# A change to a kernel

A Trainium2 kernel in raw Bass. Each change is traced through the code before it is run; then its result is given, and at the end why.

## The inputs

From the reference program:

~~~python
D_MODEL = 1024
BATCH = 1
SEQ = 512
DEPTH = 1
CTX_LEN = 256
GRID_W = 64
RET_W = D_MODEL // 2
RET_HEADS = 4
RET_HEAD_DIM = RET_W // RET_HEADS
FOURIER_W = D_MODEL - RET_W
FOURIER_GROUPS = 4
FOURIER_GROUP_DIM = FOURIER_W // FOURIER_GROUPS
MIX_W = RET_W + FOURIER_W
IN_W = 4 * RET_W + FOURIER_W
D_FF = ((8 * D_MODEL // 3 + 127) // 128) * 128
CONV_WIDTH = 3
CHUNK = 128
ROPE_BASE = 10000.0
NORM_EPS = 1e-6
N_MOD = 6
CONV_WIDTH_2 = D_MODEL // 2
CONV_KERNEL = 31
N_HEADS = 8
HEAD_DIM = 64
ATT_WIDTH = N_HEADS * HEAD_DIM
N_BRANCH = 2
D_FF_2 = -(-8 * D_MODEL // (3 * 256)) * 256
IN_COLS = 2 * CONV_WIDTH_2 + 3 * ATT_WIDTH + N_BRANCH * D_MODEL
Q_BLOCK = 128
EPS = 1e-6
_drawn_inputs = setup_inputs
def setup_inputs(seed=0):
    out = dict(first_inputs(seed))
    for name, value in second_inputs(seed + 1).items():
        if name != "x":
            out[name + "_2"] = value
    return out
def setup_inputs(seed=0):
    import zlib
    import numpy as np
    out = dict(_drawn_inputs(seed))
    spreads = {}
    factors = {'conv_b': 5.012,
     'pre_mix_g_2': 5.974,
     'post_mix_g_2': 6.766,
     'pre_ffn_g_2': 16.84,
     'post_ffn_g_2': 29.122,
     'conv_b_2': 8.0,
     'conv_ln_g_2': 29.369,
     'conv_ln_b_2': 28.141}
    for name, (base, spread) in spreads.items():
        noise = np.random.default_rng([zlib.crc32(name.encode()), seed]).standard_normal(out[name].shape)
        drawn = base * np.exp(spread * noise) if base else spread * noise
        out[name] = __import__('jax').numpy.asarray(drawn.astype(out[name].dtype))
    for name, factor in factors.items():
        out[name] = (out[name] * factor).astype(out[name].dtype)
    return out
~~~

## The kernel

This version passes the check below. Parts that the changes do not touch are left out, as marked.

~~~python
from contextlib import ExitStack
import numpy as np
import concourse.bass as bass
from concourse import mybir
P = 128
D, L, LC = 1024, 512, 256
KT = D // P
TT, TC = L // P, LC // P
HEADS, HD = 4, 128
RET = HEADS * HD
GROUPS = 4
FF = ((8 * D // 3 + 127) // 128) * 128
FT = FF // P
ROW = 64
NH2, HD2 = 8, 64
CW = 512
CT = CW // P
TAPS = 31
# ... lines 19 to 56 left out
def build(nc, weights, ada, x_t, ctx_t, vecs, rope, band, pos, csd, masks, out):
    F, R = mybir.dt.float32, mybir.dt.float32r
    ALU, ACT = mybir.AluOpType, mybir.ActivationFunctionType
    mult, add, sub = ALU.mult, ALU.add, ALU.subtract
    stack = ExitStack()
    with stack:
        KB = 1024
# ... lines 64 to 69 left out
        def over(name, shape, at, dt=F):
            return nc.alloc_sbuf_tensor_at(name, shape, dt, offset=int(at))
        xT = fix("xT", [P, KT, L])
        H0 = base[0]
        hH, hL = fix("hH", [P, KT, L], R), fix("hL", [P, KT, L], R)
# ... lines 75 to 78 left out
        ones = fix("ones", [P, P])
# ... lines 80 to 82 left out
        rstd = fix("rstd", [P, L])
        scratch = fix("scratch", [P, 2, L])
        ada_acc = fix("ada_acc", [P, 2, 256])
        mod0 = fix("mod0", [P, 16, 2])
        mod = fix("mod", [P, 2 * ADA_LATER])
        gm = fix("gm", [P, 2, KT])
# ... lines 89 to 93 left out
        U = base[0]
# ... lines 95 to 97 left out
        qH, qL = over("qH", [P, HEADS, L], U + 32 * KB, R), over("qL", [P, HEADS, L], U + 40 * KB, R)
        ktmp = over("ktmp", [P, 4, L], U + 32 * KB)
        tmp0 = over("tmp0", [P, 4, L], U + 32 * KB)
        kctmp = over("kctmp", [P, 2, 256], U + 40 * KB)
        sH, sL = over("sH", [P, 2, HEADS, P], U + 48 * KB, R), over("sL", [P, 2, HEADS, P], U + 52 * KB, R)
        hcH, hcL = over("hcH", [P, KT, LC], U + 56 * KB, R), over("hcL", [P, KT, LC], U + 64 * KB, R)
        qtmp = over("qtmp", [P, 4, L], U + 56 * KB)
        kcH, kcL = over("kcH", [P, TC, 2, 256], U + 72 * KB, R), over("kcL", [P, TC, 2, 256], U + 76 * KB, R)
        m0row = over("m0row", [2, 16 * P], U + 64 * KB)
# ... lines 107 to 112 stand in the diff
        csdH, csdL = over("csdH", [P, 256], U + 93.5 * KB, R), over("csdL", [P, 256], U + 94.5 * KB, R)
        decay = (over("decay0", [P, BAND], U + 56 * KB), over("decay1", [P, BAND], U + 96 * KB))
        sqacc = over("sqacc", [P, L], U + 99.5 * KB)
        xi = over("xi", [P, 2, L], U + 59.5 * KB)
        aF = over("aF", [P, 2, L], U + 63.5 * KB)
        aH, aL = over("aH", [P, 2, L], U + 67.5 * KB, R), over("aL", [P, 2, L], U + 71.5 * KB, R)
# ... lines 119 to 127 left out
        uT, cacc = over("uT", [P, CT, L], U), over("cacc", [P, CT, L], U + 8 * KB)
        q2H, q2L = over("q2H", [P, 4, L], U + 16 * KB, R), over("q2L", [P, 4, L], U + 24 * KB, R)
        k2H, k2L = over("k2H", [P, 4, L], U + 32 * KB, R), over("k2L", [P, 4, L], U + 40 * KB, R)
        v2H, v2L = over("v2H", [P, TT, CW], U + 48 * KB, R), over("v2L", [P, TT, CW], U + 56 * KB, R)
        gates = over("gates", [P, 16, L], U + 64 * KB)
        mgH, mgL = over("mgH", [P, KT, L], U + 64 * KB, R), over("mgL", [P, KT, L], U + 80 * KB, R)
        spH = (over("spH0", [P, 1280], H0, R), over("spH1", [P, 1280], U + 96 * KB, R))
        spL = (over("spL0", [P, 1280], H0 + 5 * KB, R), over("spL1", [P, 1280], U + 101 * KB, R))
        atH, atL = over("atH", [P, 2, L], H0 + 10 * KB, R), over("atL", [P, 2, L], H0 + 14 * KB, R)
        maskR = over("maskR", [P, 4, P], H0 + 18 * KB, R)
        sptmp = over("sptmp", [P, 2, L], H0 + 20 * KB)
# ... lines 139 to 145 stand in the diff
        class Sems:
            def __getattr__(self, name):
                if name not in sems:
# ... lines 149 to 154 left out
        def v(name, i, n=1):
            return vec[:, VAT[name] + i:VAT[name] + i + n]
# ... lines 157 to 163 left out
        class Chain:
            def __init__(self, eng, sem):
                self.eng, self.sem, self.n, self.extra = eng, sem, 0, None
            def link(self, ins):
                self.n += 1
                ins.then_inc(self.sem, 1)
                self.eng.wait_ge(self.sem, self.n if self.extra is None else self.extra + self.n)
# ... lines 171 to 176 left out
        def _(sp):
            sp.dma_start(vec[:, :], vecs).then_inc(s.vec_in, 16)
            sp.dma_start(ctxT[:, :, :], ctx_t).then_inc(s.ctx_in, 16)
            sp.dma_start(ident2[:, :], masks[0:2, 0, 0:2]).then_inc(s.ident2_in, 16)
            for i in range(ADA_FIRST):
                sp.dma_start(adaf[:, i, :], ada[i]).then_inc(adaf_in[i], 16)
                if i == 1:
                    for j in range(2):
                        half = slice(j * KT // 2, (j + 1) * KT // 2)
                        sp.dma_start(xT[:, half, :], x_t[:, half, :]).then_inc(s.x_in, 16)
# ... lines 187 to 234 left out
            for k in range(KT):
                sp.wait_ge(s.x_new, 3 * KT + k + 1)
                sp.dma_start(out[:, k, :], xT[:, k, :]).then_inc(s.out_done, 16)
            sp.wait_ge(s.out_done, 16 * KT)
        @block.gpsimd
        def _(pool):
            nc.gpsimd.memset(eps[:, :], EPS).then_inc(s.eps_ready, 1)
            nc.gpsimd.memset(ones[:, :], 1.0).then_inc(s.ones_ready, 1)
        @block.scalar
        def _(act):
            A = nc.scalar.activation
            own = Chain(act, s.act_own)
            def split_hi(c, slot, first=False):
# ... lines 248 to 250 left out
                A(WH[:, slot, :], raw[:, slot, :], ACT.Copy).then_inc(s.hi_done, 1)
            def norm_hi(m, tmp, hi, width, mul_s, done_s, shift):
                for k in range(KT):
                    act.wait_ge(mul_s, m * KT + k + 1)
                    A(hi[:, k, :], tmp[:, k % 4, 0:width], ACT.Identity, bias=shift(k)).then_inc(done_s, 1)
            def inverse_root(to, mean_of, scale, ready):
                own.link(A(to, mean_of, ACT.Ln, bias=eps[:, :], scale=scale))
                A(to, to, ACT.Exp, scale=-0.5).then_inc(ready, 1)
            def pin_ln_exp():
                act.preload_act_table_set("natural_log_exp_and_others")
            act.wait_ge(s.vec_in, 16)
            A(csil[:, :, 0], v("c", 0, KT), ACT.Silu).then_inc(s.csil_ready, 1)
            A(csil[:, :, 1], v("cc", 0, KT), ACT.Silu).then_inc(s.csil_ready, 1)
            A(csil2[:, :], v("c2", 0, KT), ACT.Silu).then_inc(s.csil_ready, 1)
# ... lines 265 to 290 stand in the diff
            act.wait_ge(s.lg_ready, 1)
            for d in range(2):
                for h in range(HEADS):
                    A(zeta[:, d, h, :], v("mpos", d * TC, TC), ACT.Exp,
                      scale=lg[:, 0, d * HEADS + h:d * HEADS + h + 1]).then_inc(s.zeta_exp, 1)
# ... lines 296 to 310 stand in the diff
                    act.wait_ge(summed, i - 1)
                A(tmp[0:64, i % 2, :], pb[64:128, :], ACT.Copy)
                A(tmp[64:128, i % 2, :], pb[0:64, :], ACT.Copy).then_inc(swapped, 1)
                act.wait_ge(summed, i + 1)
                A(dst[:, head, :], tmp[:, 2 + i % 2, :], ACT.Copy).then_inc(hi, 1)
            def states_hi(p):
                act.wait_ge(s.state_done, p + 1)
                A(sH[:, :, 2 * p:2 * p + 2, :],
                  bank[3][:, :].rearrange("p (d h e) -> p d h e", d=2, h=2), ACT.Copy).then_inc(s.state_hi, 1)
            for p in range(2):
# ... lines 321 to 325 left out
                for tt in range(TC):
# ... lines 327 to 329 left out
                    A(kcH[:, tt, :, :], kctmp[:, :, :], ACT.Copy).then_inc(s.kc_hi, 1)
                split_hi(2 * p + 2, 0)
                for n in range(2):
                    act.wait_ge(s.mm_done, done(2 * p + 1, n, 3))
                    A(vH[:, 2 * n:2 * n + 2, 256 * p:256 * p + 256],
                      bank[n][:, :].rearrange("p (t e) -> p t e", t=2), ACT.Copy).then_inc(s.v_hi, 1)
                act.wait_ge(s.mm_done, done(2 * p + 1, 2, 3))
                A(vcH[:, :, :], bank[2][:, :].rearrange("p (t e) -> p t e", t=2), ACT.Copy).then_inc(s.vc_hi, 1)
# ... lines 338 to 347 left out
            def token_decays(h):
                if h:
                    act.wait_ge(s.cross_read, h)
                A(xi[:, 0, :], posT[:, :], ACT.Exp, scale=lg[:, 0, h:h + 1]).then_inc(s.xi_ready, 1)
                A(xi[:, 1, :], posT[:, :], ACT.Exp, scale=lg[:, 1, HEADS + h:HEADS + h + 1],
                  bias=lg[:, 2, HEADS + h:HEADS + h + 1]).then_inc(s.xi_ready, 1)
            def o_square(h):
                act.wait_ge(s.o_sum, h + 1)
                A(scratch[:, 1, :], oT[:, h, :], ACT.Square).then_inc(s.osq_ready, 1)
# ... lines 357 to 387 left out
            for g in range(GROUPS + 1):
                for n in range(2):
# ... lines 390 to 395 left out
                    A(fcH[:, g % 2, 2 * n:2 * n + 2, :], bank[n][:, :].rearrange("p (t e) -> p t e", t=2),
                      ACT.Copy).then_inc(s.fc_hi, 1)
                if g:
                    act.wait_ge(s.mm_done, dft_done(g - 1))
                    A(mixH[:, 3 + g, :], bank[4 + (g - 1) % 2][:, :], ACT.Copy).then_inc(s.mix_hi, 1)
            split_hi(C_G, 0)
            for p in range(2):
                split_hi(C_G + p + 1, 1 - p)
                for n in range(2):
# ... lines 405 to 408 left out
                    A(scratch[:, i % 2, :], bank[n][:, :], ACT.Silu).then_inc(s.g_silu, 1)
                    act.wait_ge(s.g_mul, i + 1)
                    A(mixH[:, i, :], scratch[:, i % 2, :], ACT.Copy).then_inc(s.mix_hi, 1)
            def out_squares(m, n, done_at):
# ... lines 413 to 420 left out
                A(to, bank[n % 4][:, :], ACT.Square).then_inc(s.ysq_ready, 1)
            def out_root(m):
                act.wait_ge(s.ystat_done, m + 1)
# ... lines 424 to 431 left out
            def down_square(m, c0, skip):
                pin_ln_exp()
                for p in range(4):
                    for j in range(3):
                        if 3 * p + j != skip:
                            split_hi(c0 + 3 * p + j + 1, (3 * p + j + 1) % 2)
                    for n in range(2):
# ... lines 439 to 445 stand in the diff
            def next_norm(m):
                squares_of_x(m)
# ... lines 448 to 450 left out
                norm_hi(m, tmp1, hH, L, s.norm_mul, s.h_hi, lambda k: mod[:, at + k:at + k + 1])
# ... lines 452 to 455 left out
            with act.Fori(0, FT // 2) as i:
                for j in range(2):
                    for x, tmp in enumerate((tA, tB)):
# ... lines 459 to 461 left out
                        A(tmp[:, j, :], bank[2 * j + x][:, :], ACT.Identity, bias=vec[:, bass.ds(2 * i + b, 1)],
                          scale=vec[:, bass.ds(2 * i + w, 1)]).then_inc(s.conv_mid, 1)
                    split_hi(2 * i + (C_UP + j + 2), j)
                    act.wait_ge(s.bank_free, 4 * i + (B_UP + 2 * j + 1))
                    A(tA[:, j, :], tA[:, j, :], ACT.Silu).then_inc(s.ffn_silu, 1)
                    act.wait_ge(s.ffn_mul, 2 * i + j + 1)
                    A(GH[:, bass.ds(2 * i + j, 1), :], tB[:, j:j + 1, :], ACT.Copy).then_inc(s.ffn_hi, 1)
            down_square(1, C_DOWN, 0)
            next_norm(2)
            for i in range(4):
# ... lines 472 to 475 left out
                else:
                    act.wait_ge(s.h_lo, 3 * KT)
                A(scratch[:, i % 2, :], bank[2 * (i % 2) + 1][:, :], ACT.Sigmoid).then_inc(s.u_sig, 1)
            for c0, ready in ((C_K2, s.k2_hi), (C_V2, s.v2_hi), (C_Q2, s.q2_hi)):
                for i in range(4):
# ... lines 481 to 484 left out
                    if c0 == C_K2:
                        A(k2H[:, i, :], bank[i][:, :], ACT.Copy).then_inc(ready, 1)
                    elif c0 == C_V2:
                        A(v2H[:, 2 * n:2 * n + 2, 256 * (i // 2):256 * (i // 2) + 256],
                          bank[i][:, :].rearrange("p (t e) -> p t e", t=2), ACT.Copy).then_inc(ready, 1)
                    else:
                        A(q2H[:, i, :], bank[i][:, :], ACT.Copy, scale=HD2 ** -0.5).then_inc(ready, 1)
            for p in range(8):
                split_hi(C_GATES + p + 1, (p + 1) % 2)
                for n in range(2):
# ... lines 495 to 500 stand in the diff
            for i in range(4 * NH2 + 4):
                k = i - 4
                z, sp_, w = bank[Z_BANKS[i % 6]], sptmp[:, i % 2, 0:P * (i % 4 + 1)], P * (i % 4 + 1)
                if i < 4 * NH2:
# ... lines 505 to 515 left out
                if i < 4 * NH2:
                    act.wait_ge(s.sp_abs, i + 1)
                    A(sp_, sp_, ACT.Exp, scale=-1.0).then_inc(s.sp_exp, 1)
                if k >= 0:
                    act.wait_ge(s.at_exp, k + 1)
                    if k >= 2:
                        act.wait_ge(s.pv2_done, k - 1)
                    A(atH[:, k % 2, 0:w], atF[:, k % 2, 0:w], ACT.Copy).then_inc(s.at_hi, 1)
# ... lines 524 to 540 stand in the diff
                    act.wait_ge(s.mg_sum, n + 1)
                    A(mgH[:, n, :], scratch[:, 0, :], ACT.Copy).then_inc(s.mg_hi, 1)
            out_norm_square(2, C_O)
            next_norm(3)
            act.preload_act_table(ACT.Silu)
            with act.Fori(0, FT // 2) as i:
                for j in range(2):
                    split_hi(2 * i + (C_UP2 + j + 1), 1 - j)
                    act.wait_ge(s.mm_done, 32 * i + done(C_UP2 + j, 0, 2))
                    A(tA[:, j, :], bank[2 * j][:, :], ACT.Silu).then_inc(s.ffn2_silu, 1)
                    act.wait_ge(s.bank_free, 4 * i + (B_UP2 + 2 * j + 2))
                    A(GH[:, bass.ds(2 * i + j, 1), :], tB[:, j:j + 1, :], ACT.Copy).then_inc(s.ffn2_hi, 1)
            down_square(3, C_DOWN2, 11)
        @block.vector
        def _(dve):
            V = nc.vector
            TT_, TS, STT = V.tensor_tensor, V.tensor_scalar, V.scalar_tensor_tensor
            own = Chain(dve, s.dve_own)
            def split_lo(c, slot):
                dve.wait_ge(s.hi_done, c + 1)
                TT_(WL[:, slot, :], raw[:, slot, :], WH[:, slot, :], sub).then_inc(s.lo_done, 1)
# ... lines 562 to 578 left out
                    ada_half_job(a, slot, half, c_col)
            ada_next = [0]
            def ada_now():
# ... lines 582 to 593 stand in the diff
                        dve.wait_ge(hi_s, m * KT + q + 1)
                        STT(lo[:, q, :], tmp[:, q % 4, 0:width], shift(q), hi[:, q, :], add, sub).then_inc(lo_s, 1)
            dve.wait_ge(s.vec_in, 16)
# ... lines 597 to 602 stand in the diff
            TS(lg[:, 2, :], lg[:, 0, :], float(L + 1), None, mult).then_inc(s.lg_ready, 1)
            dve.wait_ge(s.csil_ready, 3)
            for i in range(FT // 2):
                own.link(V.tensor_copy(csil_up[:, i, :], csil[:, :, 0] if JOBS_UP + i < 16 else csil2[:, :]))
            dve.wait_ge(s.zeta_exp, 2 * HEADS)
            own.link(TS(zeta[:, :, :, :], zeta[:, :, :, :], HD ** -0.5, None, mult))
            dve.wait_ge(s.csd_hi, 1)
            TT_(csdL[:, :], csd_in[:, :], csdH[:, :], sub).then_inc(s.csd_lo, 1)
            split_lo(0, 0)
            dve.wait_ge(s.mod0_done, 4)
            for j in range(2):
                b3 = bank[4][:, 0:32].rearrange("p (n j) -> p n j", j=2)
# ... lines 615 to 628 stand in the diff
                    dve.wait_ge(s.rope_in, 16)
                dve.wait_ge(swapped, i + 1)
                TT_(tmp[:, 2 + i % 2, :], pb[:, :], ropeT[:, 0, :], mult)
                own.link(TT_(tmp[:, i % 2, :], tmp[:, i % 2, :], ropeT[:, 1, :], mult))
                TT_(tmp[:, 2 + i % 2, :], tmp[:, 2 + i % 2, :], tmp[:, i % 2, :], add).then_inc(summed, 1)
                dve.wait_ge(hi_s, i + 1)
                TT_(lo[:, head, :], tmp[:, 2 + i % 2, :], hi[:, head, :], sub).then_inc(lo_s, 1)
            def states_lo(p):
                dve.wait_ge(s.state_hi, p + 1)
                TT_(sL[:, :, 2 * p:2 * p + 2, :], bank[3][:, :].rearrange("p (d h e) -> p d h e", d=2, h=2),
                    sH[:, :, 2 * p:2 * p + 2, :], sub).then_inc(s.state_lo, 1)
            for p in range(2):
# ... lines 641 to 646 left out
                for tt in range(TC):
# ... lines 648 to 656 left out
                    TT_(kcL[:, tt, :, :], kctmp[:, :, :], kcH[:, tt, :, :], sub).then_inc(s.kc_lo, 1)
                ada_now()
                split_lo(2 * p + 2, 0)
                for n in range(2):
                    dve.wait_ge(s.v_hi, 2 * p + n + 1)
                    TT_(vL[:, 2 * n:2 * n + 2, 256 * p:256 * p + 256],
                        bank[n][:, :].rearrange("p (t e) -> p t e", t=2),
                        vH[:, 2 * n:2 * n + 2, 256 * p:256 * p + 256], sub).then_inc(s.v_lo, 1)
# ... lines 665 to 804 left out
            def modulation(summed, a, b, read):
                dve.wait_ge(s.ada_summed, summed)
                bias = v("b_ada", 16 + a, b - a) if b <= 32 else v("b_ada2", a - 32, b - a)
# ... lines 808 to 813 left out
            with dve.Fori(0, FT // 2) as i:
                own.enter(i, 2 * (2 + 3))
                for j in range(2):
# ... lines 817 to 825 left out
                    for x, (t, b, w) in enumerate(views):
                        STT(t[:, :, 0:ROW - 1], b[:, :, 1:ROW], vec[:, bass.ds(2 * i + w + 4 * FT, 1)],
                            t[:, :, 0:ROW - 1], mult, add).then_inc(s.bank_free, 1)
# ... lines 829 to 831 left out
                    TT_(tB[:, j, :], tA[:, j, :], tB[:, j, :], mult).then_inc(s.ffn_mul, 1)
# ... lines 833 to 842 left out
            for i in range(4):
                split_lo(C_U + i + 1, (i + 1) % 2)
                dve.wait_ge(s.u_sig, i + 1)
                TT_(uT[:, i, :], bank[2 * (i % 2)][:, :], scratch[:, i % 2, :], mult).then_inc(s.bank_free, 2)
# ... lines 847 to 850 left out
            conv_n = [0]
            def conv_taps(count):
                for _ in range(count):
                    o = conv_n[0]
                    if o == TAPS * CT:
                        return
                    conv_n[0] += 1
                    shift, k = divmod(o, CT)
                    w = v("cw2", (TAPS - 1 - shift) * CT + k)
                    if shift == 0:
                        dve.wait_ge(s.bank_free, B_K2)
                        TS(cacc[:, k, :], uT[:, k, :], w, v("cb2", k), mult, add).then_inc(s.conv_tap, 1)
                    else:
                        dve.wait_ge(s.conv_tap, o - 3)
                        STT(cacc[:, k, shift:L], uT[:, k, 0:L - shift], w, cacc[:, k, shift:L], mult, add)\
                            .then_inc(s.conv_tap, 1)
            for c0, ready in ((C_K2, s.k2_hi), (C_V2, s.v2_hi), (C_Q2, s.q2_hi)):
                for i in range(4):
# ... lines 869 to 875 stand in the diff
                    elif c0 == C_V2:
                        at = slice(256 * (i // 2), 256 * (i // 2) + 256)
                        ins = TT_(v2L[:, 2 * n:2 * n + 2, at], bank[i][:, :].rearrange("p (t e) -> p t e", t=2),
                                  v2H[:, 2 * n:2 * n + 2, at], sub)
                    else:
                        ins = STT(q2L[:, i, :], bank[i][:, :], HD2 ** -0.5, q2H[:, i, :], mult, sub)
# ... lines 882 to 888 stand in the diff
                    w = P * (k % 4 + 1)
                    dve.wait_ge(s.sp_ln, k + 1)
                    if k >= 2:
                        dve.wait_ge(s.sp_lo, k - 1)
                    STT(spF[:, k % 2, 0:w], bank[Z_BANKS[k % 6]][:, 0:w], 0.0, sptmp[:, k % 2, 0:w], ALU.max, add)\
# ... lines 894 to 903 left out
                if 0 <= i - 4 < 4 * NH2:
# ... lines 905 to 907 left out
                    TT_(atL[:, k % 2, 0:w], atF[:, k % 2, 0:w], atH[:, k % 2, 0:w], sub).then_inc(s.at_lo, 1)
                if i >= 9 and i % 4 == 1:
                    h = (i - 9) // 4
                    r = 64 * (h % 2)
                    dve.wait_ge(s.pv2_done, 4 * h + 4)
                    V.tensor_copy(q2H[r:r + 64, h // 2, :], bank[4 + h % 2][r:r + 64, :]).then_inc(s.o2_hi, 1)
# ... lines 914 to 929 stand in the diff
                    n = 2 * p + x
                    dve.wait_ge(s.mm_done, done(C_MERGE + p, x, 2))
                    if n:
                        dve.wait_ge(s.mg_lo, n)
                    TT_(scratch[:, 0, :], gates[:, n, :], bank[2 * x][:, :], mult)
                    TT_(scratch[:, 1, :], gates[:, 8 + n, :], bank[2 * x + 1][:, :], mult).then_inc(s.bank_free, 2)
                    dve.wait_ge(s.bank_free, B_MERGE + 2 * (n + 1))
                    TT_(scratch[:, 0, :], scratch[:, 0, :], scratch[:, 1, :], add).then_inc(s.mg_sum, 1)
                    dve.wait_ge(s.mg_hi, n + 1)
                    TT_(mgL[:, n, :], scratch[:, 0, :], mgH[:, n, :], sub).then_inc(s.mg_lo, 1)
            out_phase(2, C_O, B_O)
            with dve.Fori(0, FT // 2) as i:
                for j in range(2):
# ... lines 943 to 945 left out
                    TT_(tB[:, j, :], tA[:, j, :], bank[2 * j + 1][:, :], mult).then_inc(s.bank_free, 2)
# ... lines 947 to 951 left out
        def _(pe):
            mm = nc.tensor.matmul
# ... lines 954 to 961 left out
            def project(o, slot, n, src_h, src_l, ks, start=True, stop=True, ready=None):
                for x, (kb, k) in enumerate(ks):
                    if ready is not None:
                        pe.wait_ge(ready[0], ready[1] + k + 1)
# ... lines 966 to 970 left out
            def ada_sum(a, slot, col):
                pe.wait_ge(s.ada_read, 2 * a + 2)
                for j in range(2):
                    ins = mm(bank[7][:, col(j)], ada_acc[:, slot, P * j:P * j + P], ones[:, 0:1], start=True, stop=True,
                             skip_group_check=True)
                ins.then_inc(s.ada_summed, 1)
            def ada_now():
                a = ada_next[0] - 1
                ada_next[0] += 1
                if a < 0:
                    return
# ... lines 982 to 994 stand in the diff
                if q == 0:
                    pe.wait_ge(s.ident2_in, 16)
                for j in range(4):
                    t = 4 * q + j
                    ins = mm(bank[4][:, 2 * t:2 * t + 2], m0row[:, P * t:P * t + P], ident2[:, :], start=True,
                             stop=True, skip_group_check=True)
                ins.then_inc(s.mod0_done, 1)
            for c in range(ADA_FIRST):
                pe.wait_ge(adaf_in[c], 16)
                for k in range(KT):
# ... lines 1005 to 1013 stand in the diff
            have(0)
            for p in range(2):
                slot, c = 0, 2 * p
                have(c)
                for n in range(2):
                    if p:
                        pe.wait_ge(s.v_lo, n + 1)
                    project(bank[n][:, :], slot, n, hH, hL, ALL, ready=(s.h_lo, 0))\
# ... lines 1022 to 1035 left out
                for tt in range(TC):
# ... lines 1037 to 1042 left out
                    for k in range(KT):
                        pe.wait_ge(s.hc_lo, k + 1)
# ... lines 1045 to 1111 left out
            for p in range(2):
                have(C_F + p)
                for n in range(2):
# ... lines 1115 to 1118 left out
                    project(bank[2 + n][:, :], p, n, hH, hL, ALL).then_inc(s.mm_done, step(n, 2))
# ... lines 1120 to 1152 left out
            for p in range(2):
                have(C_G + p)
                for n in range(2):
# ... lines 1156 to 1159 left out
                    project(bank[n][:, :], p, n, hH, hL, ALL).then_inc(s.mm_done, step(n, 2))
                ada_now()
            def out_stat(m):
                pe.wait_ge(s.ysq_used, 6 * m + 6)
                mm(bank[4][:, :], ones[:, :], sqacc[:, :], start=True, stop=False)
                pe.wait_ge(s.ysq_ready, (m + 1) * KT)
# ... lines 1166 to 1172 stand in the diff
                pe.wait_ge(s.bank_free, t - 3)
            def out_phase(m, c0, free0, src_h, src_l, ready, jobs=0):
                for p in range(4):
# ... lines 1176 to 1189 left out
            def down_phase(m, c0, free0, ready):
                for p in range(4):
                    for j in range(3):
# ... lines 1193 to 1195 left out
                        for n in range(2):
# ... lines 1197 to 1199 left out
                            ins = project(bank[t % 4][:, :], c % 2, n, GH, GL, ks, j == 0, j == 2,
                                          ready=(ready, 0) if p == 0 and n == 0 else None)
# ... lines 1202 to 1214 left out
            with pe.Fori(0, FT // 2) as i:
                for j in range(2):
                    have(2 * i + (C_UP + j))
                    for x in range(2):
                        pe.wait_ge(s.bank_free, 4 * i + (B_UP + 2 * j + x - 3))
                        if j == 0 and x == 0:
                            project(bank[0][:, :], 0, 0, hH, hL, ALL, ready=(s.h_lo, KT)).then_inc(s.mm_done, 1)
                        else:
                            project(bank[2 * j + x][:, :], j, x, hH, hL, ALL).then_inc(s.mm_done, step(x, 2))
# ... lines 1224 to 1227 left out
            for i in range(4):
                have(C_U + i)
                for x in range(2):
                    free(B_U + 2 * i + x)
                    project(bank[2 * (i % 2) + x][:, :], i % 2, x, hH, hL, ALL,
                            ready=(s.h_lo, 2 * KT) if i == x == 0 else None).then_inc(s.mm_done, step(x, 2))
                a = JOBS_DOWN + 11 + i
                ada_sum(a, (a + 1) % 2, lambda jj: slice(2 * a + jj, 2 * a + jj + 1))
            for c0, free0 in ((C_K2, B_K2), (C_V2, B_V2), (C_Q2, B_Q2)):
                for i in range(4):
# ... lines 1238 to 1248 left out
                    else:
                        ins = project(bank[i][:, :], c % 2, n, hH, hL, ALL)
                    ins.then_inc(s.mm_done, step(n, 2))
            for i in range(16):
                if i % 2 == 0:
                    have(C_GATES + i // 2)
                if i < 4:
                    free(B_MERGE + i)
# ... lines 1257 to 1264 stand in the diff
                    j, w = 3 - x, P * (x + 1)
                    r = slice(64 * (h % 2), 64 * (h % 2) + 64)
# ... lines 1267 to 1287 left out
                if i >= 5:
# ... lines 1289 to 1291 left out
                    if x == 0 and h >= 2:
                        pe.wait_ge(s.o2_lo, h - 1)
                    hs = slice(P * (h // 2), P * (h // 2) + P)
# ... lines 1295 to 1310 stand in the diff
                have(C_MERGE + p)
                for x in range(2):
# ... lines 1313 to 1318 stand in the diff
            with pe.Fori(0, FT // 2) as i:
                for j in range(2):
                    have(2 * i + (C_UP2 + j))
                    for x in range(2):
                        pe.wait_ge(s.bank_free, 4 * i + (B_UP2 + 2 * j + x - 3))
                        project(bank[2 * j + x][:, :], j, x, hH, hL, ALL,
                                ready=(s.h_lo, 3 * KT) if j == x == 0 else None).then_inc(s.mm_done, step(x, 2))
# ... lines 1326 to 1329 left out
def col(i, width=P):
# ... lines 1331 to 1412 left out
~~~

## The check

Each version is built for the chip and then run in the instruction-level simulator with its race detector on. The run must end, and the outputs must be finite and agree with the reference within bounds. A version can fail by a data race, a semaphore race, a deadlock, NaN or inf, wrong values, a read of memory that it has not written, or a refusal by the build. The simulator fills memory that was never written with NaN and refuses most reads of bytes that still belong to an earlier tile.

## Change 1, to the kernel above

~~~diff
--- before.py
+++ after.py
@@ -107,6 +107,8 @@
         csd_in = over("csd_in", [P, 256], U + 72 * KB)
         ctxT = over("ctxT", [P, KT, LC], U + 76 * KB)
         vcH, vcL = over("vcH", [P, TC, 256], U + 80 * KB, R), over("vcL", [P, TC, 256], U + 82 * KB, R)
+        csqacc = over("csqacc", [P, LC], U + 96 * KB)
+        crstd = over("crstd", [P, LC], U + 97 * KB)
         ropeT = over("ropeT", [P, 2, L], U + 84 * KB)
         bandT = over("bandT", [P, BAND], U + 88 * KB)
         posT = over("posT", [P, L], U + 91.5 * KB)
@@ -139,7 +141,8 @@
         spF = over("spF", [P, 2, L], H0 + 24 * KB)
         atF = over("atF", [P, 2, L], H0 + 28 * KB)
         mask_in = over("mask_in", [P, 4, P], H0 + 28 * KB)
-        cH, cL = over("cH", [P, CT, L], H0, R), over("cL", [P, CT, L], H0 + 8 * KB, R)
+        lnsq = over("lnsq", [P, CT, L], U + 96 * KB)
+        cH, cL = over("cH", [P, CT, L], U, R), over("cL", [P, CT, L], U + 8 * KB, R)
         assert U + 106 * KB <= nc.sbuf_usable_end, (U, nc.sbuf_usable_end)
         bank = [stack.enter_context(nc.psum_tensor(f"bank{i}", [P, 512], F)) for i in range(8)]
         sems = {}
@@ -265,26 +268,27 @@
             pin_ln_exp()
             act.wait_ge(s.ctx_in, 16)
             for k in range(KT):
-                if k >= 2:
-                    act.wait_ge(s.csq_used, k - 1)
-                A(scratch[:, k % 2, 0:LC], ctxT[:, k, :], ACT.Square).then_inc(s.csq_ready, 1)
+                if k >= 3:
+                    act.wait_ge(s.csq_used, k - 2)
+                A(scratch[:, k % 2, 0:LC] if k else csqacc[:, :], ctxT[:, k, :], ACT.Square).then_inc(s.csq_ready, 1)
+            act.wait_ge(s.x_in, 32)
+            for k in range(KT):
+                if k == 1:
+                    act.wait_ge(s.csq_used, KT - 1)
+                if k >= 3:
+                    act.wait_ge(s.xsq0_used, k - 2)
+                A(scratch[:, k % 2, :] if k else sqacc[:, :], xT[:, k, :], ACT.Square).then_inc(s.xsq0_ready, 1)
             def squares_of_x(m):
                 for k in range(KT):
-                    if m == 0:
-                        act.wait_ge(s.x_in, 32)
-                        if k < 2:
-                            act.wait_ge(s.csq_used, KT)
+                    act.wait_ge(s.x_new, (m - 1) * KT + k + 1)
+                    if k < 2:
+                        act.wait_ge(s.ystat_done, m)
                     else:
-                        act.wait_ge(s.x_new, (m - 1) * KT + k + 1)
-                        if k < 2:
-                            act.wait_ge(s.ystat_done, m)
-                    if k >= 2:
-                        act.wait_ge(s.xsq_used, m * KT + k - 1)
+                        act.wait_ge(s.xsq_used, (m - 1) * KT + k - 1)
                     A(scratch[:, k % 2, :], xT[:, k, :], ACT.Square).then_inc(s.xsq_ready, 1)
-            squares_of_x(0)
-            act.wait_ge(s.csq_used, KT)
+            act.wait_ge(s.cstat_done, 1)
             act.wait_ge(s.eps_ready, 1)
-            inverse_root(rstd[:, 0:LC], bank[6][:, 0:LC], 1.0 / D, s.croot_ready)
+            inverse_root(crstd[:, :], bank[6][:, 0:LC], 1.0 / D, s.croot_ready)
             act.wait_ge(s.lg_abs, 1)
             own.link(A(lg[:, 1, :], lg[:, 1, :], ACT.Exp))
             A(lg[:, 1, :], lg[:, 1, :], ACT.Ln, bias=1.0).then_inc(s.lg_ln, 1)
@@ -296,15 +300,15 @@
             act.wait_ge(s.csd_in, 16)
             A(csdH[:, :], csd_in[:, :], ACT.Copy).then_inc(s.csd_hi, 1)
             split_hi(0, 0, True)
+            act.wait_ge(s.xstat_done, 1)
+            inverse_root(rstd[:, :], bank[5][:, :], 1.0 / D, s.xroot_ready)
             for q in range(4):
                 act.wait_ge(s.mod0_sum, 2 * q + 2)
                 A(m0row[:, 4 * P * q:4 * P * (q + 1)], bank[q][0:2, :], ACT.Copy).then_inc(s.mod0_row, 1)
             act.wait_ge(s.mod0_ready, 2)
+            norm_hi(0, tmp0, hH, L, s.norm_mul, s.h_hi, lambda k: mod0[:, k, 0:1])
             norm_hi(0, tmp0, hcH, LC, s.cnorm_mul, s.hc_hi, lambda k: mod0[:, k, 1:2])
-            act.wait_ge(s.cnorm_mul, KT)
-            act.wait_ge(s.xsq_used, KT)
-            inverse_root(rstd[:, :], bank[5][:, :], 1.0 / D, s.xroot_ready)
-            norm_hi(0, tmp0, hH, L, s.norm_mul, s.h_hi, lambda k: mod0[:, k, 0:1])
+            act.wait_ge(s.hc_lo, KT)
             def rope_tile(i, tmp, pb, dst, head, done, swapped, summed, hi):
                 act.wait_ge(s.mm_done, done)
                 if i >= 2:
@@ -439,7 +443,7 @@
                         out_squares(m, 2 * p + n, done(c0 + 3 * p + 2, n, 2))
                 out_root(m)
             def x_root(m):
-                act.wait_ge(s.xsq_used, (m + 1) * KT)
+                act.wait_ge(s.xsq_used, m * KT)
                 if m:
                     act.wait_ge(s.x_new, m * KT)
                 inverse_root(rstd[:, :], bank[5][:, :], 1.0 / D, s.xroot_ready)
@@ -495,6 +499,18 @@
                     i = 2 * p + n
                     act.wait_ge(s.mm_done, done(C_GATES + p, n, 2))
                     A(gates[:, i, :], bank[i % 4][:, :], ACT.Sigmoid).then_inc(s.gate_sig, 1)
+                if p == 6:
+                    for k in range(CT):
+                        act.wait_ge(s.ln_center, k + 1)
+                        A(lnsq[:, k, :], cacc[:, k, :], ACT.Square).then_inc(s.lnsq_ready, 1)
+            pin_ln_exp()
+            act.wait_ge(s.lnvar_done, 1)
+            inverse_root(rstd[:, :], bank[5][:, :], 1.0 / CW, s.lnroot_ready)
+            act.preload_act_table(ACT.Silu)
+            for k in range(CT):
+                act.wait_ge(s.ln_mul, k + 1)
+                own.link(A(cacc[:, k, :], cacc[:, k, :], ACT.Silu, scale=v("lng", k), bias=v("lnb", k)))
+                A(cH[:, k, :], cacc[:, k, :], ACT.Copy).then_inc(s.c_hi, 1)
             pin_ln_exp()
             act.wait_ge(s.mask_in, 16)
             A(maskR[:, :, :], mask_in[:, :, :], ACT.Copy).then_inc(s.mask_ready, 1)
@@ -524,17 +540,6 @@
                 if i < 4 * NH2:
                     act.wait_ge(s.sp_exp, i + 1)
                     A(sp_, sp_, ACT.Ln, bias=1.0).then_inc(s.sp_ln, 1)
-            for k in range(CT):
-                act.wait_ge(s.ln_center, k + 1)
-                if k >= 2:
-                    act.wait_ge(s.lnsq_used, k - 1)
-                A(scratch[:, k % 2, :], cacc[:, k, :], ACT.Square).then_inc(s.lnsq_ready, 1)
-            act.wait_ge(s.lnvar_done, 1)
-            inverse_root(rstd[:, :], bank[5][:, :], 1.0 / CW, s.lnroot_ready)
-            for k in range(CT):
-                act.wait_ge(s.ln_mul, k + 1)
-                own.link(A(cacc[:, k, :], cacc[:, k, :], ACT.Silu, scale=v("lng", k), bias=v("lnb", k)))
-                A(cH[:, k, :], cacc[:, k, :], ACT.Copy).then_inc(s.c_hi, 1)
             for p in range(4):
                 split_hi(C_MERGE + p + 1, (p + 1) % 2)
                 for n in (2 * p, 2 * p + 1):
@@ -582,12 +587,12 @@
                 a = ada_next[0]
                 ada_next[0] += 1
                 ada_job(a, a % 2, (lambda k: csil[:, k, 0:1]) if a < 16 else (lambda k: csil2[:, k:k + 1]), a < 2)
-            def norm_lo(m, tmp, src, width, hi, lo, shift, gain, mul_s, hi_s, lo_s):
+            def norm_lo(m, tmp, src, width, hi, lo, shift, gain, mul_s, hi_s, lo_s, root=rstd):
                 for k in range(KT + 2):
                     if k < KT:
                         if k >= 4:
                             dve.wait_ge(lo_s, m * KT + k - 3)
-                        STT(tmp[:, k % 4, 0:width], src[:, k, :], gain(k), rstd[:, 0:width], mult, mult)\
+                        STT(tmp[:, k % 4, 0:width], src[:, k, :], gain(k), root[:, 0:width], mult, mult)\
                             .then_inc(mul_s, 1)
                     if k >= 2:
                         q = k - 2
@@ -597,6 +602,12 @@
             dec = v("dec", 0, 2 * HEADS)
             STT(lg[:, 1, :], dec, -1.0, dec, mult, ALU.min).then_inc(s.lg_abs, 1)
             own.link(TS(lg[:, 0, :], dec, 0.0, None, ALU.min))
+            for acc, width, ready, used in ((csqacc, LC, s.csq_ready, s.csq_used), (sqacc, L, s.xsq0_ready, s.xsq0_used)):
+                for k in range(1, KT):
+                    dve.wait_ge(ready, k + 1)
+                    if k > 1:
+                        dve.wait_ge(used, k - 1)
+                    TT_(acc[:, :], acc[:, :], scratch[:, k % 2, 0:width], add).then_inc(used, 1)
             dve.wait_ge(s.lg_ln, 1)
             own.link(TT_(lg[:, 0, :], lg[:, 0, :], lg[:, 1, :], sub))
             TS(lg[:, 1, :], lg[:, 0, :], -1.0, None, mult)
@@ -615,14 +626,14 @@
                 own.link(TT_(mod0[:, :, j], b3[:, :, j], v("b_ada", 0, 16), add))
                 STT(gm[:, j, :], mod0[:, 8:16, j], 1.0, v("g0", 0, KT), add, mult).then_inc(s.mod0_ready, 1)
             dve.wait_ge(s.mod0_ready, 2)
-            dve.wait_ge(s.croot_ready, 1)
-            dve.wait_ge(s.xsq_used, KT)
-            norm_lo(0, tmp0, ctxT, LC, hcH, hcL, lambda k: mod0[:, k, 1:2], lambda k: gm[:, 1, k:k + 1],
-                    s.cnorm_mul, s.hc_hi, s.hc_lo)
-            dve.wait_ge(s.hc_lo, KT)
             dve.wait_ge(s.xroot_ready, 1)
             norm_lo(0, tmp0, xT, L, hH, hL, lambda k: mod0[:, k, 0:1], lambda k: gm[:, 0, k:k + 1],
                     s.norm_mul, s.h_hi, s.h_lo)
+            dve.wait_ge(s.h_lo, KT)
+            dve.wait_ge(s.croot_ready, 1)
+            norm_lo(0, tmp0, ctxT, LC, hcH, hcL, lambda k: mod0[:, k, 1:2], lambda k: gm[:, 1, k:k + 1],
+                    s.cnorm_mul, s.hc_hi, s.hc_lo, crstd)
+            dve.wait_ge(s.hc_lo, KT)
             def rope_tile(i, tmp, pb, hi, lo, head, done_at, swapped, summed, hi_s, lo_s):
                 dve.wait_ge(s.mm_done, done_at)
                 if i == 0:
@@ -869,7 +880,7 @@
                     c, n = c0 + i // 2, i % 2
                     if n == 0:
                         split_lo(c + 1, (c + 1) % 2)
-                        conv_taps(9)
+                        conv_taps(10)
                     dve.wait_ge(ready, i + 1)
                     if c0 == C_K2:
                         ins = TT_(k2L[:, i, :], bank[i][:, :], k2H[:, i, :], sub)
@@ -882,7 +893,19 @@
                     ins.then_inc(s.bank_free, 1)
             for p in range(8):
                 split_lo(C_GATES + p + 1, (p + 1) % 2)
-                conv_taps(9)
+                conv_taps(11)
+                if p == 6:
+                    assert conv_n[0] == TAPS * CT
+                    dve.wait_ge(s.lnsum_done, 1)
+                    own.link(TS(rstd[:, :], bank[6][:, :], 1.0 / CW, None, mult))
+                    for k in range(CT):
+                        TT_(cacc[:, k, :], cacc[:, k, :], rstd[:, :], sub).then_inc(s.ln_center, 1)
+            dve.wait_ge(s.lnroot_ready, 1)
+            for k in range(CT):
+                TT_(cacc[:, k, :], cacc[:, k, :], rstd[:, :], mult).then_inc(s.ln_mul, 1)
+            for k in range(CT):
+                dve.wait_ge(s.c_hi, k + 1)
+                TT_(cL[:, k, :], cacc[:, k, :], cH[:, k, :], sub).then_inc(s.c_lo, 1)
             for i in range(4 * NH2 + 6):
                 if 0 <= i - 1 < 4 * NH2:
                     k = i - 1
@@ -914,16 +937,6 @@
                     dve.wait_ge(s.o2_hi, h + 1)
                     TT_(q2L[r:r + 64, h // 2, :], bank[4 + h % 2][r:r + 64, :], q2H[r:r + 64, h // 2, :], sub)\
                         .then_inc(s.o2_lo, 1)
-            dve.wait_ge(s.lnsum_done, 1)
-            own.link(TS(rstd[:, :], bank[6][:, :], 1.0 / CW, None, mult))
-            for k in range(CT):
-                TT_(cacc[:, k, :], cacc[:, k, :], rstd[:, :], sub).then_inc(s.ln_center, 1)
-            dve.wait_ge(s.lnroot_ready, 1)
-            for k in range(CT):
-                TT_(cacc[:, k, :], cacc[:, k, :], rstd[:, :], mult).then_inc(s.ln_mul, 1)
-            for k in range(CT):
-                dve.wait_ge(s.c_hi, k + 1)
-                TT_(cL[:, k, :], cacc[:, k, :], cH[:, k, :], sub).then_inc(s.c_lo, 1)
             for p in range(4):
                 split_lo(C_MERGE + p + 1, (p + 1) % 2)
                 for x in range(2):
@@ -982,13 +995,7 @@
                 if a == 9:
                     pe.wait_ge(s.mod_read, 1)
                 ada_sum(a, a % 2, lambda j: slice(2 * a + j, 2 * a + j + 1))
-            def stat(b, src, width, ready, count, done_s, n, of, final):
-                pe.wait_ge(ready, count)
-                ins = mm(bank[b][:, 0:width], ones[:, :], src, start=(n == 0), stop=(n == of - 1))
-                ins.then_inc(final if n == of - 1 and final is not None else done_s, 1)
             pe.wait_ge(s.ones_ready, 1)
-            for k in range(KT):
-                stat(6, scratch[:, k % 2, 0:LC], LC, s.csq_ready, k + 1, s.csq_used, k, KT, None)
             pe.wait_ge(s.csil_ready, 2)
             def mod0_turn(q):
                 pe.wait_ge(s.mod0_row, q + 1)
@@ -1005,9 +1012,12 @@
                     ins = mm(bank[c // 2][0:2, 256 * (c % 2):256 * (c % 2) + 256], csil[:, k, :],
                              adaf[:, c, 256 * k:256 * k + 256], start=(k == 0), stop=(k == KT - 1))
                 ins.then_inc(s.mod0_sum, 1)
-                if c == 3:
-                    for k in range(KT):
-                        stat(5, scratch[:, k % 2, :], L, s.xsq_ready, k + 1, s.xsq_used, k, KT, None)
+                if c == 0:
+                    pe.wait_ge(s.csq_used, KT - 1)
+                    mm(bank[6][:, 0:LC], ones[:, :], csqacc[:, :], start=True, stop=True).then_inc(s.cstat_done, 1)
+                if c == 2:
+                    pe.wait_ge(s.xsq0_used, KT - 1)
+                    mm(bank[5][:, :], ones[:, :], sqacc[:, :], start=True, stop=True).then_inc(s.xstat_done, 1)
                 if c >= 3 and c % 2:
                     mod0_turn(c // 2 - 1)
             mod0_turn(3)
@@ -1166,7 +1176,7 @@
                 mm(bank[4][:, :], ones[:, :], scratch[:, 1, :], start=False, stop=True).then_inc(s.ystat_done, 1)
             def x_stats(m):
                 for k in range(KT):
-                    pe.wait_ge(s.xsq_ready, m * KT + k + 1)
+                    pe.wait_ge(s.xsq_ready, (m - 1) * KT + k + 1)
                     mm(bank[5][:, :], ones[:, :], scratch[:, k % 2, :], start=(k == 0), stop=(k == KT - 1))\
                         .then_inc(s.xsq_used, 1)
             def free(t):
@@ -1257,8 +1267,20 @@
                 else:
                     pe.wait_ge(s.gate_sig, i - 3)
                 project(bank[i % 4][:, :], (i // 2) % 2, i % 2, hH, hL, ALL).then_inc(s.mm_done, step(i % 2, 2))
+                if i == 12:
+                    pe.wait_ge(s.conv_tap, TAPS * CT)
+                    for k in range(CT):
+                        ins = mm(bank[6][:, :], ones[:, :], cacc[:, k, :], start=(k == 0), stop=(k == CT - 1))
+                    ins.then_inc(s.lnsum_done, 1)
+                if i == 14:
+                    for k in range(CT):
+                        pe.wait_ge(s.lnsq_ready, k + 1)
+                        ins = mm(bank[5][:, :], ones[:, :], lnsq[:, k, :], start=(k == 0), stop=(k == CT - 1))
+                    ins.then_inc(s.lnvar_done, 1)
             pe.wait_ge(s.mask_ready, 1)
             pe.wait_ge(s.bank_free, B_MERGE)
+            pe.wait_ge(s.ln_center, 1)
+            pe.wait_ge(s.lnroot_ready, 1)
             for i in range(4 * NH2 + 5):
                 if i < 4 * NH2:
                     h, x = divmod(i, 4)
@@ -1295,16 +1317,6 @@
                     w = P * (x + 1)
                     mm3(bank[4 + h % 2][:, L - w:L], v2H[:, 3 - x, hs], v2L[:, 3 - x, hs], atH[:, k % 2, 0:w],
                         atL[:, k % 2, 0:w], x == 0, x == 3, True).then_inc(s.pv2_done, 1)
-            pe.wait_ge(s.conv_tap, TAPS * CT)
-            for k in range(CT):
-                ins = mm(bank[6][:, :], ones[:, :], cacc[:, k, :], start=(k == 0), stop=(k == CT - 1))
-            ins.then_inc(s.lnsum_done, 1)
-            for k in range(CT):
-                pe.wait_ge(s.lnsq_ready, k + 1)
-                if k == 0:
-                    pe.wait_ge(s.o2_lo, NH2)
-                mm(bank[5][:, :], ones[:, :], scratch[:, k % 2, :], start=(k == 0), stop=(k == CT - 1))\
-                    .then_inc(s.lnsq_used if k < CT - 1 else s.lnvar_done, 1)
             pe.wait_ge(s.at_exp, 4 * NH2)
             pe.wait_ge(s.c_lo, CT)
             for p in range(4):
@@ -1313,6 +1325,8 @@
                     for y in range(2):
                         free(B_MERGE + 4 * p + 2 * x + y) if 4 * p + 2 * x + y >= 4 else None
                         src = (cH, cL) if y == 0 else (q2H, q2L)
+                        if p == x == 0 and y == 1:
+                            pe.wait_ge(s.o2_lo, NH2)
                         ins = project(bank[2 * x + y][:, :], p % 2, x, *src, [(4 * y + k, k) for k in range(4)])
                     ins.then_inc(s.mm_done, step(x, 2))
             out_phase(2, C_O, B_O, mgH, mgL, (s.mg_lo, 0))
~~~

### Trace

1. Hunks in order.
- New SBUF `csqacc` (U+96 KB, 1 KB) and `crstd` (U+97 KB, 1 KB). New `lnsq` (U+96 KB, 8 KB). `cH` moves to U and `cL` to U+8 KB, both from H0.
- ACT start: context squares go to `csqacc`/`scratch`, then x squares to `sqacc`/`scratch` under `xsq0_ready`. `squares_of_x` loses m = 0. The context root goes to `crstd` after `cstat_done`.
- ACT: x root and x norm come before the context norm, with a closing wait on `hc_lo`. `x_root` counts m*KT.
- ACT: LayerNorm squares at gate p = 6; root, Silu and `cH` before the mask; the old block is removed.
- DVE: `norm_lo` gains `root`; two accumulation loops; norms swapped; `conv_taps` 10 and 11; LayerNorm moved up.
- PE: `stat` is removed. Single ones-matmuls go to banks 6 and 5, `x_stats` is shifted, LayerNorm sums follow gates 12 and 14, attention has two new waits, and the `o2_lo` wait moves into the merge.

2. Does a square overwrite a `scratch` slot before DVE adds it? ACT k=0 writes `csqacc`, k=1 slot 1, k=2 slot 0. At k=3, slot 1 again, it waits `csq_used` 1, the add of k=1. At k=7 it waits 5, the add of k=5 from slot 1. DVE at k=1 waits ready 2, which covers the accumulator and slot 1; at k=2 it waits used 1, so each in-place add follows the last; at k=7 it waits used 6. Seven adds match the PE's `KT - 1`. The x loop writes `sqacc` at k=0 and waits `csq_used` 7 at k=1, so slot 1 is free; its k=3 waits `xsq0_used` 1. The counts agree.

3. Can the start deadlock? DVE's adds need only ACT's squares and the adds before them, and ACT's x squares need only `x_in`, the context adds and DVE's earlier x adds. PE at c=0 needs `adaf_in`, `csil_ready` and 7 adds, then gives `cstat_done`. ACT gives the context root and, since `lg_abs` comes before DVE's adds, `lg_ln`. DVE goes on to `lg_ready`, and ACT to `zeta_exp`, `csd_hi` and `split_hi(0, 0, True)`. PE at c=2 gives `xstat_done`; at c=3 `mod0_turn(0)` waits for `mod0_row` 1. ACT writes that after the x root, needing only `xstat_done` and `mod0_sum` 2, both issued earlier. No cycle.

4. Are the new early buffers free? `bandT` runs 88 to 91.5 KB, so BAND is 3.5 KB and `decay1` covers 96 to 99.5, over `csqacc` and `crstd`; `sqacc` starts at 99.5. The decay writes are not printed, but ACT passes `act.wait_ge(s.hc_lo, KT)` after the last `crstd` read. `sqacc` is read by PE before `xstat_done`. The placement of `adaf` is left out; the printed `m0row` at U+64 KB and eight 8 KB chunks suit U to U+64 KB, but that line is unseen.

5. Does the swapped norm order break `tmp0`? DVE waits `h_lo` KT before the first context STT. Each `h_lo` follows ACT's `h_hi` read of the same slot, so both readers are finished. The context norm reads `crstd` after `croot_ready`. `hcL` overwrites `m0row` at U+64, whose PE reads ended at `mod0_done` 4. PE may now start K projections in banks 0 and 1 while the context norm runs; bank 0's `m0row` reader signalled `mod0_row`, which PE awaited. ACT and DVE both wait `hc_lo` KT before rope work writes U+32 KB.

6. Banks 5 and 6 at the start: ACT's Ln on bank 6 is followed by an `own.link` wait, and bank 5's likewise. Later PE work waits `h_lo`, after `xroot_ready`, which follows both on ACT. Ordered.

7. The xsq counts: m=0 no longer increments `xsq_ready` or `xsq_used`. For m=1, squares k=2 waits used 1, PE k=0 waits ready 1, and `x_root` waits 8. m=3 ends at 24 on both sides. Every printed user is shifted; users in omitted lines cannot be checked.

8. Does convolution finish before the assertion? Three tensors with two calls of 10 give 60; gates p=0..5 add 66, reaching the cap of 124 in p=5. The assert at p=6 holds. PE waits `conv_tap` 124 after gate 12; DVE gets there in p=5 without needing gate 12, since `split_lo` there needs only ACT's split for chunk 6.

9. Can the LayerNorm in the gates deadlock? PE after 12 posts `lnsum_done`, then does 13. DVE p=6 first does `split_lo` for chunk 7, then centres. ACT p=6 needs gates 12 and 13, neither waiting on centring, then squares. PE 14 needs chunk 7 (already split) and `gate_sig` 11, then waits the squares, and 15 waits `gate_sig` 12. ACT p=7 needs 14 and 15. DVE p=7 splits, then waits `lnroot_ready`, given after `lnvar_done`. It runs through.

10. Are `cacc` and `rstd` safe? The linked mean precedes the subtractions; ACT's root overwrites `rstd` after `ln_center` 4. The multiplies wait `lnroot_ready`; ACT's in-place Silu waits `ln_mul` and is linked before the Copy.

11. Now `cL` covers exactly `cacc`: does writing one destroy the other? Slot k of each is 2 KB at U+8 KB+2k. `TT_(cL[:, k, :], cacc[:, k, :], cH[:, k, :], sub)` is in place at equal addresses, after `c_hi` k+1, so ACT's reads are done and no other slot is touched. `cH` covers `uT`, last read by taps counted in the 124 that PE awaited before `lnsum_done`. Both are written in the R type before the merge reads them.

12. `lnsq` covers 96 to 104 KB, shared with `spH1`, `spL1` and `sqacc`, and with the earlier `csqacc`, `crstd` and `decay1`. Attention's ACT writes come after `lnvar_done`, DVE's after `lnroot_ready`. The last printed-phase `sqacc` use ended before next_norm(2), which gave these gates their input. Closed for the printed users.

13. Attention reuses banks 5 and 6: `pe.wait_ge(s.ln_center, 1)` follows the linked read of bank 6, and `lnroot_ready` follows bank 5's. At the merge, bank 0 may be written before `o2_lo`; its score readers end with `at_exp` 32, still awaited, and the pending o2 reads are in banks 4 and 5. `q2H`/`q2L` are first read at y=1, right after the new wait on `o2_lo` NH2.

14. Engines and tables: the new operands are SBUF, or PSUM with one PSUM input. Per the Trainium skill's ScalarE page, a function needs its set active; `pin_ln_exp()` precedes the root and Silu is preloaded. Matmul groups in banks 5 and 6 start with `start=True`, which the PSUM page requires.

15. Weighing: no fault was met. The riskiest access is `cL` over `cacc`, closed by `dve.wait_ge(s.c_hi, k + 1)`. What remains is unseen overlays at U+96 KB and above and unseen waits. The forecast is that the version will pass.

Verdict before the run: it passes the check (chance of passing: 83 in 100).

### Result

The version passed the check.

## Why change 1 passed

A near version failed with a data race:

~~~text
RaceCondition: Single-core race (core 0)
READ(q2H_124) without proper synchronization with prior op WRITE(q2H_124) which is DVE instruction #1130, but this READ is only synchronized with DVE instructions through #1129.
Prior Instruction I-4102 : DVE TensorCopy wait:S[pv2_done]>=32 out=[dt.float32r@q2H_124_set+132608:[[2048, 64], [1, 512]]] in=[dt.float32@bank5_set+32768:[[512, 64], [1, 512]]]  update:S[o2_hi]++1
[cut]
~~~

From that version to this one:

~~~diff
--- before.py
+++ after.py
@@ -1326,4 +1326,6 @@
                         free(B_MERGE + 4 * p + 2 * x + y) if 4 * p + 2 * x + y >= 4 else None
                         src = (cH, cL) if y == 0 else (q2H, q2L)
+                        if p == x == 0 and y == 1:
+                            pe.wait_ge(s.o2_lo, NH2)
                         ins = project(bank[2 * x + y][:, :], p % 2, x, *src, [(4 * y + k, k) for k in range(4)])
                     ins.then_inc(s.mm_done, step(x, 2))
~~~

The easy break is the final head's write to `q2H`. Moving the LayerNorm block out of the stretch before the merge also removed its `pe.wait_ge(s.o2_lo, NH2)`, which had guarded the merge. What remains in the attention loop, `pe.wait_ge(s.o2_lo, h - 1)`, reaches only 6 at h = 7. `at_exp` and `c_lo` say nothing about head 7's copy.

This version waits `pe.wait_ge(s.o2_lo, NH2)` at `p == x == 0 and y == 1`, just before the merge's first `q2H`/`q2L` matmul. DVE increments `o2_lo` after waiting `o2_hi`, so a count of 8 covers both the copies into `q2H` and the writes of `q2L`.

The near version differs only by these two lines. Its message names DVE #1130, a TensorCopy with `pv2_done>=32` reading bank5: h = 7, since 4·7+4 = 32 and 4 + 7 % 2 = 5. The reader is synchronised only through #1129. The reader is not named, but the write's offset, 132608 = 64·2048 + 3·512, is slot 3 of `q2H` from partition 64, and the added wait stands just before the merge's y = 1 matmuls, so it is a merge matmul on slot 3 and not the first one, which reads slot 0. The rule is in the code and message: engines run independently, so the reader needs a wait that covers that write, here the one on `o2_lo`.

On a chip. No chip run of this version is shown, and a pass in the simulator leaves that open.

The trace in hindsight. The forecast was right. Step 13 decided it, naming the new wait on `o2_lo` NH2 right before the y=1 read; the final ranking put `cL` over `cacc` first, and the near version shows the `q2H` read to be a real exposure. Recounted: 60 + 66 taps against a cap of 124, 7 adds, 24 squares after m=3, and `gate_sig` 11 and 12 all hold. Steps 4, 7 and 12 rested partly on left-out lines: the `adaf` placement, the decay writes and unseen users of the counts. Step 13's bank 0 remark rests on the unprinted `Z_BANKS`. The pass settles these doubts for the simulator's check only.

To carry over. When a block is moved earlier, list every wait it carried and find which later reader on that engine relied on it. Then recount whether the remaining waits on that semaphore reach the last writer.
